# A change to a kernel

A Trainium2 kernel in Tile for eight cores. Each change is traced through the code before it is run; then its result is given, and at the end why.

## The inputs

From the reference program:

~~~python
D_MODEL = 2048
BATCH = 1
SEQ = 256
DEPTH = 1
BRANCH_WIDTH = 1024
N_BRANCH = 3
DIL_PAIRS = ((128, 1), (512, 4), (2048, 16))
N_DIL_GROUPS = 3
A_HEADS = 8
A_HEAD_DIM = 128
HY_BANDS = 16
HY_EMB_DIM = 1 + 2 * HY_BANDS
HY_FFN = 64
HY_ORDER = 2
HY_SHORT = 3
HY_TARGET = 1e-2
HY_FAST_PCT = 0.3
HY_SLOW_PCT = 1.5
C_HEADS = 8
C_QK_DIM = 64
C_V_DIM = 128
Q_BLOCK = 128
N_BUCKETS = 32
REL_MAX_DIST = 1024
N_BIAS_HEADS = N_DIL_GROUPS * A_HEADS + C_HEADS
NORM_EPS = 1e-6
NEG = -1e30
A_QKV_COLS = N_DIL_GROUPS * 3 * A_HEADS * A_HEAD_DIM
B_IN_COLS = (HY_ORDER + 1) * BRANCH_WIDTH
C_QKV_COLS = 2 * 2 * C_HEADS * C_QK_DIM + C_HEADS * C_V_DIM
MERGE_COLS = N_BRANCH * D_MODEL
COL_SIZES = (A_QKV_COLS, BRANCH_WIDTH, B_IN_COLS, BRANCH_WIDTH, C_QKV_COLS, BRANCH_WIDTH, MERGE_COLS)
IN_COLS = int(sum(COL_SIZES))
SPLITS = [int(s) for s in np.cumsum(COL_SIZES)[:-1]]
kernel_name = "hybrid_dilated_hyena_diffattn_encoder"
_drawn_inputs = setup_float32
def setup_float32(seed: int = 0) -> dict:
    key = jax.random.key(0)
    ks = jax.random.split(key, 20)
    f32 = jnp.float32
    nrm = lambda k, shape, s: jax.random.normal(k, shape, f32) * s
    return {
        "x": nrm(ks[0], (BATCH, SEQ, D_MODEL), 1.0),
        "norm_g": 1.0 + nrm(ks[1], (DEPTH, D_MODEL), 0.02),
        "final_g": 1.0 + nrm(ks[2], (D_MODEL,), 0.02),
        "w_in": nrm(ks[3], (DEPTH, D_MODEL, IN_COLS), D_MODEL ** -0.5),
        "merge_b": nrm(ks[4], (DEPTH, N_BRANCH, D_MODEL), 0.02),
        "rel_bias": nrm(ks[5], (N_BUCKETS, N_BIAS_HEADS), 0.2),
        "hy_conv": nrm(ks[6], (DEPTH, HY_SHORT, B_IN_COLS), HY_SHORT ** -0.5),
        "hy_w1": nrm(ks[7], (DEPTH, HY_EMB_DIM, HY_FFN), HY_EMB_DIM ** -0.5),
        "hy_b1": nrm(ks[8], (DEPTH, HY_FFN), 0.1),
        "hy_freq": 1.0 + nrm(ks[9], (DEPTH, 2, HY_FFN), 0.05),
        "hy_w2": nrm(ks[10], (DEPTH, HY_FFN, HY_FFN), HY_FFN ** -0.5),
        "hy_b2": nrm(ks[11], (DEPTH, HY_FFN), 0.1),
        "hy_w3": nrm(ks[12], (DEPTH, HY_FFN, HY_ORDER * 2 * BRANCH_WIDTH), 0.05 * HY_FFN ** -0.5),
        "hy_skip": nrm(ks[13], (DEPTH, HY_ORDER, BRANCH_WIDTH), 0.5),
        "diff_lam": nrm(ks[14], (DEPTH, 4, C_QK_DIM), 0.1),
        "diff_g": 1.0 + nrm(ks[15], (DEPTH, C_V_DIM), 0.02),
        "w_proj": nrm(ks[16], (DEPTH, N_BRANCH, BRANCH_WIDTH, D_MODEL), BRANCH_WIDTH ** -0.5),
        "w_out": nrm(ks[17], (DEPTH, D_MODEL, D_MODEL), D_MODEL ** -0.5),
    }
def setup_float32(seed=0):
    import zlib
    import numpy as np
    out = dict(_drawn_inputs(seed))
    spreads = {}
    factors = {'norm_g': 4.696,
     'final_g': 7.653,
     'merge_b': 8.0,
     'hy_b1': 8.0,
     'hy_freq': 8.0,
     'hy_b2': 8.0,
     'diff_g': 64.0,
     'rel_bias': 3.768}
    for name, (base, spread) in spreads.items():
        noise = np.random.default_rng([zlib.crc32(name.encode()), seed]).standard_normal(out[name].shape)
        drawn = base * np.exp(spread * noise) if base else spread * noise
        out[name] = __import__('jax').numpy.asarray(drawn.astype(out[name].dtype))
    for name, factor in factors.items():
        out[name] = (out[name] * factor).astype(out[name].dtype)
    return out
def setup_inputs():
    return {k: jnp.asarray(v).astype(jnp.bfloat16) for k, v in setup_float32(0).items()}
~~~

## The kernel

This version passes the check below.

~~~python
import math
import numpy as np
import ml_dtypes
import concourse.bass as bass
import concourse.tile as tile
from concourse import mybir
from concourse.masks import make_identity
from concourse.libnrt import PhysicalAddress
from concourse.replica_groups import get_dma_mask_from_physical, logical_to_physical_core_id
F32 = mybir.dt.float32
BF16 = mybir.dt.bfloat16
F16 = mybir.dt.float16
I32 = mybir.dt.int32
ALU = mybir.AluOpType
ACTF = mybir.ActivationFunctionType
AX = mybir.AxisListType
S = 256
D = 2048
KT = 16
EPS = 1e-6
NEG = -1e30
def input_shard_spec():
    ax = ("core_a", "core_b", "hbm")
    return {
        "merge_b": (None, None, ax),
        "hy_skip": (None, None, ax),
        "w_proj": (None, None, None, ax),
        "w_out": (None, None, ax),
    }
def _bf(a):
    return np.ascontiguousarray(a).astype(ml_dtypes.bfloat16)
def _t5_bucket(rel):
    nb = 16
    max_exact = 8
    ret = (rel > 0).astype(np.int32) * nb
    n = np.abs(rel)
    nf = np.maximum(n, 1).astype(np.float32)
    large = max_exact + (
        np.log(nf / np.float32(max_exact)) / np.float32(math.log(1024 / max_exact)) * np.float32(nb - max_exact)
    ).astype(np.int32)
    large = np.minimum(large, nb - 1)
    return ret + np.where(n < max_exact, n, large)
def _constants():
    c = {}
    t = np.arange(S).reshape(128, 2)
    ang = 2 * np.pi * t[:, :, None] * (np.arange(128) + 0.5) / 512.0
    c["ft"] = _bf(np.stack([np.cos(ang), -np.sin(ang)], axis=2))
    c["gi"] = _bf(np.stack([np.cos(ang), -np.sin(ang)], axis=2).transpose(3, 1, 2, 0) / 256.0)
    tl = np.linspace(0.0, 1.0, S, dtype=np.float32)[:, None]
    w = np.float32(2.0 * math.pi) * np.arange(S, dtype=np.float32)[:, None] / np.float32(S)
    fb = np.linspace(1e-4, 15, 16, dtype=np.float32)[None]
    z = np.concatenate([tl, np.cos(fb * w), -np.sin(fb * w)], axis=-1).astype(np.float32)
    parts, left = [], np.ascontiguousarray(z.T)
    for _ in range(3):
        parts.append(_bf(left))
        left = left - parts[-1].astype(np.float32)
    c["zfeat"] = np.concatenate(parts, axis=0)
    maxd = math.log(1e-2) / 0.3
    mind = math.log(1e-2) / 1.5
    deltas = np.linspace(mind, maxd, 1024, dtype=np.float32)
    decay = np.exp(-tl * np.abs(deltas)[None]).astype(np.float32)
    c["decay"] = np.ascontiguousarray(decay.reshape(128, 2, 1024))
    rel = 255 - np.arange(512)
    bk = _t5_bucket(rel)
    oh = np.zeros((32, 512), np.float32)
    oh[bk, np.arange(512)] = 1
    oh[:, 511] = 0
    c["onehot"] = _bf(oh)
    i = np.arange(S)[:, None]
    j = np.arange(S)[None, :]
    m0 = np.where(np.abs(i - j) <= 64, 0.0, NEG)
    c["mk0"] = _bf(m0.reshape(2, 128, 256).transpose(1, 0, 2)[:, :, ::-1])
    p = np.arange(128)[:, None]
    jr = np.arange(16)[None, :]
    md = [np.where((p + jr + 1) % d == 0, 0.0, NEG) for d in (4, 16)]
    c["mkd"] = _bf(np.stack(md, axis=1))
    return c
def kernel(tc: tile.TileContext, ins: dict, outs: list) -> None:
    nc = tc.nc
    x, norm_g, final_g, w_in = ins["x"], ins["norm_g"], ins["final_g"], ins["w_in"]
    out = outs[0]
    cst = {n: nc.inline_tensor(a, name="c_" + n) for n, a in _constants().items()}
    groups = [list(range(8))]
    SC = 1.0 / math.sqrt(128.0)
    def mm(o, l, r, st, sp):
        return nc.tensor.matmul(o, lhsT=l, rhs=r, start=st, stop=sp)
    from contextlib import ExitStack
    with ExitStack() as ctx:
        cp = ctx.enter_context(tc.tile_pool(name="cp", bufs=1))
        wk = ctx.enter_context(tc.tile_pool(name="wk", bufs=2))
        w1_ = ctx.enter_context(tc.tile_pool(name="wk1", bufs=1))
        wp_ = ctx.enter_context(tc.tile_pool(name="ww", bufs=5))
        x_ = ctx.enter_context(tc.tile_pool(name="xx", bufs=2))
        pp = ctx.enter_context(tc.psum_pool(name="pp", bufs=3))
        pt = ctx.enter_context(tc.psum_pool(name="pt", bufs=3))
        pl = ctx.enter_context(tc.psum_pool(name="pl", bufs=1))
        dr = ctx.enter_context(tc.tile_pool(name="dr", bufs=1, space=bass.MemoryType.DRAM))
        def T(shape, dt, name):
            return cp.tile(shape, dt, name=name)
        def W(name, shape=(128, KT, 256), dt=BF16):
            return wp_.tile(list(shape), dt, name=name, tag="w")
        def PT(name):
            return pt.tile([128, 512], F32, name=name, tag="t")
        def PP(name):
            return pp.tile([128, 512], F32, name=name, tag="p")
        def after(dma, ins):
            tc.add_manual_dep(
                dma.ins,
                ins.ins.name,
                mybir.DependencyInfo(mybir.DependencyClass.Sync, mybir.DependencyReason.DATA),
                reason="exchange first",
            )
        ctx.enter_context(tc.manual_schedule())
        xt = x_.tile([128, 2, 2048], BF16, name="xt", tag="x")
        ident2 = T([128, 128], BF16, "ident2")
        for tt in range(2):
            for hh in range(2):
                nc.sync.dma_start(
                    out=xt[:, tt, hh * 1024 : hh * 1024 + 1024],
                    in_=x[0, tt * 128 : tt * 128 + 128, hh * 1024 : hh * 1024 + 1024],
                )
        warm = T([128, 1], F32, "warm")
        nc.vector.memset(warm[:], 0.0)
        wz = T([128, 256], BF16, "wz")
        nc.vector.memset(wz[:], 0.0)
        warm_ps = PP("warm")
        def keep_warm(n):
            for _ in range(n):
                mm(warm_ps[:, 0:256], wz[:, 0:128], wz[:], True, True)
        keep_warm(12)
        vrow = T([16, 128], BF16, "vrow")
        hrow = T([4, 64], BF16, "hrow")
        ident = ident2[:]
        nc.scalar.dma_start(out=vrow[:], in_=norm_g[0].rearrange("(a b) -> a b", b=128))
        nc.scalar.dma_start(out=hrow[0:1, :], in_=ins["hy_b1"][:, :])
        nc.scalar.dma_start(out=hrow[1:2, :], in_=ins["hy_b2"][:, :])
        nc.scalar.dma_start(out=hrow[2:4, :], in_=ins["hy_freq"][0])
        nc.scalar.activation(warm[:], warm[:], ACTF.Sqrt)
        make_identity(nc, ident)
        pidg = nc.gpsimd.partition_id()
        pid = nc.sync.partition_id()
        w_r = w_in[0].rearrange("(kt p) c -> p kt c", p=128)
        def load_unit(name, col, stride, eng=None, p=None, n=8, behind=None):
            t = W(name)
            for k in range(0, KT, n):
                d = (eng or nc.sync).dma_start(
                    out=t[:, k : k + n, :],
                    in_=w_r[:, k : k + n, bass.ds((pid if p is None else p) * stride + col, 256)],
                )
                if behind is not None and k == 0:
                    after(d, behind)
            return t
        w1u = [load_unit("w1u0", 10240, 1024, nc.gpsimd, pidg, 4)]
        tab = T([32, 4], BF16, "tab")
        with nc.allow_non_contiguous_dma(reason="tiny table"):
            nc.gpsimd.dma_start(
                out=tab[:], in_=ins["rel_bias"].rearrange("b (g h) -> b g h", h=8)[:, :, bass.ds(pidg, 1)]
            )
        mhalf = T([128, 2], F32, "mhalf")
        nc.vector.memset(mhalf[:], -0.5)
        eps16 = T([128, 16], F32, "eps16")
        nc.vector.memset(eps16[:], EPS / 16)
        cq = T([128, 2, 256], F16, "cq")
        nc.vector.memset(cq[:], 0.0)
        finall_i = [T([128, 8, 130], I32, f"finall{t}") for t in range(2)]
        for t in finall_i:
            nc.vector.memset(t[:], 0)
        identh = T([128, 128], F16, "identh")
        nc.vector.tensor_copy(identh[:], ident)
        ssq = T([128, 2, 3], F32, "ssq")
        nc.vector.memset(ssq[:, :, 2:3], EPS)
        snd = [T([128, 8, 256], F16, f"snd{i}") for i in range(2)]
        rc = [T([128, 8, 256], F16, f"rc{i}") for i in range(2)]
        br = [T([128, 256], BF16, f"br{n}") for n in range(3)]
        allbr = [T([128, 8, 256], BF16, f"allbr{n}") for n in range(3)]
        yT = [T([128, n], BF16, f"yT{i}") for i, n in enumerate((256, 128, 128))]
        yall = [T([128, 8, n], BF16, f"yall{i}") for i, n in enumerate((256, 128, 128))]
        fin_i = [T([128, 130], I32, f"fin{t}") for t in range(2)]
        cc = ctx.enter_context(
            tc.collective(
                replica_groups=groups,
                shared_outs=[t[:] for t in rc + allbr + yall + finall_i],
                sems=10,
            )
        )
        def gather(dst, src, sem):
            inc = cc.remote_dma_broadcast_einops(dst, src, remote_sem=sem, repeat="R p f -> S p R f")
            cc.wait_inc(sem, inc, acquire=[dst])
        def gather_to_first(dst, src, sem):
            for arm in tc.SwitchCoreId([mybir.EngineType.Pool], n=128):
                rank = arm.logical % 8
                chip = [logical_to_physical_core_id(arm.logical - rank + r, arm.node_id_4) for r in range(8)]
                masks = [get_dma_mask_from_physical(c, chip[0]) for c in chip]
                to = PhysicalAddress.from_phys(chip[0], node_id=arm.node_id_4)
                cc.remote_dma(
                    dst[:, rank, :], src, remote_sem=sem, pid=to.pnc, routing_id=to.rid, dma_engine_mask=masks[rank]
                )
                if rank == 0:
                    cc.wait_inc(sem, sum(m.bit_count() for m in masks), acquire=[dst])
        def a2a(i):
            inc = cc.remote_dma_broadcast_einops(
                rc[i][:], snd[i][:], remote_sem=cc.sems[i], rearrange="R p S f -> S p R f"
            )
            cc.wait_inc(cc.sems[i], inc, acquire=[rc[i][:]])
        rstd = T([128, 2], F32, "rstd")
        ss2 = T([128, 2], F32, "ss2")
        def sq_act(tt, lo, hi, i):
            junk = wk.tile([128, 1024], BF16, name="junk", tag="junk")
            nc.scalar.activation(
                junk[:, 0 : hi - lo], xt[:, tt, lo:hi], ACTF.Square, scale=D**-0.5, accum_out=ssq[:, tt, i : i + 1]
            )
        def sq_dve(tt, lo, hi, i, init=0.0):
            junk_v = wk.tile([128, 1024], BF16, name="junkv", tag="junkv")
            return nc.vector.tensor_tensor_reduce(
                junk_v[:, 0 : hi - lo], xt[:, tt, lo:hi], xt[:, tt, lo:hi], 1.0 / D, init, ALU.mult, ALU.add,
                ssq[:, tt, i : i + 1],
            )
        def rsqrt(dst, src):
            nc.gpsimd.tensor_tensor(dst, src, mhalf[:, 0 : src.shape[1]], op=ALU.pow)
        TWO_PI = 2 * math.pi
        MAGIC = 1.5 * 2.0**23
        def sin_layer(ps, bcol, fcol, dst):
            a = w1_.tile([64, 256], F32, name="sina", tag="s1")
            nc.vector.tensor_scalar(a[:], ps, hvf[:, bcol : bcol + 1], hvf[:, fcol : fcol + 1], op0=ALU.add, op1=ALU.mult)
            n = w1_.tile([64, 256], F32, name="sinn", tag="s2")
            nc.vector.tensor_scalar(n[:], a[:], 1.0 / TWO_PI, MAGIC, op0=ALU.mult, op1=ALU.add)
            nc.vector.tensor_scalar_add(n[:], n[:], -MAGIC)
            nc.vector.scalar_tensor_tensor(a[:], n[:], -TWO_PI, a[:], op0=ALU.mult, op1=ALU.add)
            nc.vector.tensor_scalar(a[:], a[:], math.pi - 1e-6, -(math.pi - 1e-6), op0=ALU.min, op1=ALU.max)
            nc.scalar.activation(dst, a[:], ACTF.Sin)
        vps = PP("vps")
        vps_b = vps[:].bitcast(BF16)
        nc.tensor.transpose(vps_b[:, 0:16], vrow[:], ident[0:16, 0:16])
        vcol = T([128, 16], F32, "vcol")
        nc.vector.tensor_scalar_mul(vcol[:], vps_b[:, 0:16], 0.125)
        hU = x_.tile([128, KT, 256], F16, name="hU", tag="x")
        hT = [T([128, 4, 256], F16, f"hT{c}") for c in range(4)]
        xl = pl.tile([128, 1024], F32, name="xl", tag="l")
        xp = [PT(f"xt{c}")[:] for c in range(3)] + [xl[:, 0:512]]
        xp = [p.bitcast(BF16).rearrange("p (a b) -> p a b", a=8) for p in xp]
        def flip_x(tt, hh):
            for a in range(8):
                kt = hh * 8 + a
                nc.tensor.transpose(xp[tt * 2 + hh][:, a, :], xt[:, tt, kt * 128 : kt * 128 + 128], ident)
        def evict_u(c, tt, act=False):
            sl = slice(tt * 128, tt * 128 + 128)
            src = xp[tt * 2 + c // 2][:, c % 2 * 4 : c % 2 * 4 + 4, :]
            if act:
                for a in range(4):
                    kt = c * 4 + a
                    nc.scalar.activation(hU[:, kt, sl], src[:, a, :], ACTF.Copy, scale=vcol[:, kt : kt + 1])
            else:
                g_ = vcol[:, c * 4 : c * 4 + 4].unsqueeze(2).to_broadcast([128, 4, 128])
                return nc.vector.tensor_tensor(hU[:, c * 4 : c * 4 + 4, sl], src, g_, op=ALU.mult)
        for tt in range(2):
            for hh in range(2):
                flip_x(tt, hh)
        keep_warm(2)
        sq_act(0, 0, 1024, 0)
        sq_act(0, 1024, 2048, 1)
        evict_u(2, 0, True)
        evict_u(3, 0, True)
        onehot = T([32, 512], BF16, "onehot")
        nc.scalar.dma_start(out=onehot[:], in_=cst["onehot"][:])
        w1b = T([99, 64], BF16, "w1b")
        for i in range(3):
            nc.scalar.dma_start(out=w1b[i * 33 : i * 33 + 33, :], in_=ins["hy_w1"][0])
        zf = T([99, 256], BF16, "zf")
        nc.scalar.dma_start(out=zf[:], in_=cst["zfeat"][:])
        evict_u(0, 0)
        evict_u(1, 0)
        first_unit = evict_u(0, 1)
        evict_u(1, 1)
        evict_u(2, 1)
        evict_u(3, 1)
        sq_act(1, 0, 1024, 0)
        sq_dve(1, 1024, 2048, 1)
        nc.vector.reduce_sum(ss2[:], ssq[:], axis=AX.X)
        nc.scalar.activation(ss2[:], ss2[:], ACTF.Sqrt)
        nc.vector.reciprocal(rstd[:], ss2[:])
        nc.vector.tensor_scalar_mul(rstd[:], rstd[:], 8.0)
        rhl = T([128, 2, 2], BF16, "rhl")
        nc.vector.tensor_copy(rhl[:, 0], rstd[:])
        nc.vector.tensor_sub(rhl[:, 1], rstd[:], rhl[:, 0])
        w1u.append(load_unit("w1u1", 10240 + 256, 1024, behind=first_unit))
        w1u.append(load_unit("w1u2", 10240 + 512, 1024))
        w2b = T([64, 64], BF16, "w2b")
        nc.sync.dma_start(out=w2b[:], in_=ins["hy_w2"][0])
        w3b = T([64, 4, 128], BF16, "w3b")
        nc.sync.dma_start(
            out=w3b[:], in_=ins["hy_w3"][0].rearrange("f (q c) -> f q c", q=4)[:, :, bass.ds(pid * 128, 128)]
        )
        decay = T([128, 2, 128], F32, "decay")
        nc.sync.dma_start(out=decay[:], in_=cst["decay"][:, :, bass.ds(pid * 128, 128)])
        w1u.append(load_unit("w1u3", 10240 + 768, 1024))
        ft = T([128, 2, 2, 128], BF16, "ft")
        nc.sync.dma_start(out=ft[:], in_=cst["ft"][:])
        gi = T([128, 2, 2, 128], BF16, "gi")
        first = [PP("pblk") for _ in range(2)]
        for kt in range(KT):
            for j in range(2):
                mm(first[j][:, 0:256], w1u[0][:, kt, j * 128 : j * 128 + 128], hU[:, kt, :], kt == 0, kt == KT - 1)
        rbc = T([128, 256], F32, "rbc")
        def spread_rstd():
            for tt in range(2):
                for i in range(2):
                    mm(
                        xl[:, 512 + tt * 128 : 640 + tt * 128], rhl[:, i, tt : tt + 1].to_broadcast([128, 128]), ident,
                        i == 0, i == 1,
                    )
            nc.scalar.copy(rbc[:], xl[:, 512:768])
            for c in range(2):
                b1.evict(c, first[c][:, 0:256])
        def normalize(c, eng):
            eng.tensor_mul(hT[c][:], hU[:, c * 4 : c * 4 + 4, :], rbc[:].unsqueeze(1).to_broadcast([128, 4, 256]))
        w2u = [load_unit("w2u0", 0, 1024)]
        nc.sync.dma_start(out=gi[:], in_=cst["gi"][:])
        w2u.append(load_unit("w2u1", 256, 1024))
        def chunk(ps, w, raw=False, between=None):
            for kt in range(KT):
                if kt == 8 and between is not None:
                    between()
                mm(ps, w[:, kt, :], hU[:, kt, :] if raw else hT[kt // 4][:, kt % 4, :], kt == 0, kt == KT - 1)
        class Block:
            def __init__(self, units, dst, raw):
                self.units, self.dst, self.raw = units, dst, raw
            def evict(self, c, src):
                if self.raw:
                    self.last = nc.vector.tensor_mul(self.dst[:, c, :], src, rbc[:])
                else:
                    self.last = nc.scalar.copy(self.dst[:, c, :], src)
            def run(self, c, between=None):
                ps = PP("pblk")
                h = c % 2
                src = ps[:, 0:256]
                chunk(src, self.units[c // 2][:, :, h * 128 : h * 128 + 128], self.raw, between)
                self.evict(c, src)
        b1 = Block(w1u, snd[0], True)
        b1.run(2, spread_rstd)
        hid1 = T([64, 256], F32, "hid1")
        fps1 = PT("fps")
        mm(fps1[0:64, 0:256], w1b[:], zf[:], True, True)
        bps = PT("bps")
        mm(bps[0:4, :], tab[:], onehot[:], True, True)
        bvec = T([4, 512], BF16, "bvec")
        nc.vector.tensor_scalar_mul(bvec[:], bps[0:4, :], 1.0 / SC)
        bdr = dr.tile([4, 512], BF16, name="bdr")
        nc.gpsimd.dma_start(out=bdr[:], in_=bvec[:])
        normalize(2, nc.gpsimd)
        bias = T([128, 4, 2, 256], BF16, "bias")
        bd = bdr[:]
        for qr in range(2):
            nc.gpsimd.dma_start(
                out=bias[:, :, qr, :],
                in_=bass.AP(bd.tensor, bd.offset + 128 * qr, [[1, 128], [512, 4], [1, 256]]),
            )
        vrow2 = T([16, 128], BF16, "vrow2")
        nc.gpsimd.dma_start(out=vrow2[0:6, :], in_=ins["merge_b"][0].rearrange("n (h b) -> (n h) b", b=128))
        nc.gpsimd.dma_start(
            out=vrow2[6:15, :],
            in_=ins["hy_conv"][0].rearrange("j (s c) -> (j s) c", s=3)[:, bass.ds(pidg * 128, 128)],
        )
        nc.gpsimd.dma_start(out=vrow2[15:16, :], in_=ins["diff_g"][:, :])
        skipb = T([128, 2, 128], BF16, "skipb")
        nc.gpsimd.dma_start(out=skipb[:], in_=ins["hy_skip"][0].partition_broadcast(128))
        dlam = T([128, 4, 64], BF16, "dlam")
        nc.gpsimd.dma_start(out=dlam[:], in_=ins["diff_lam"][0].partition_broadcast(128))
        mk0 = T([128, 2, 256], BF16, "mk0")
        mkd = T([128, 2, 16], BF16, "mkd")
        nc.gpsimd.dma_start(out=mk0[:], in_=cst["mk0"][:])
        nc.gpsimd.dma_start(out=mkd[:], in_=cst["mkd"][:])
        hvf = T([64, 4], F32, "hvf")
        hps_ = pl.tile([128, 1024], F32, name="hvps", tag="l")
        nc.tensor.transpose(hps_[:].bitcast(BF16)[0:64, 0:4], hrow[:], ident[0:4, 0:4])
        nc.vector.tensor_copy(hvf[:], hps_[:].bitcast(BF16)[0:64, 0:4])
        sin_layer(fps1[0:64, 0:256], 0, 2, hid1[:])
        b1.run(3)
        b1.run(4)
        hid1s = T([64, 2, 256], BF16, "hid1s")
        nc.vector.tensor_copy(hid1s[:, 0], hid1[:])
        nc.vector.tensor_sub(hid1s[:, 1], hid1[:], hid1s[:, 0])
        hid2 = T([64, 256], BF16, "hid2")
        fps = PT("fps")
        for i in range(2):
            mm(fps[0:64, 0:256], w2b[:], hid1s[:, i], i == 0, i == 1)
        sin_layer(fps[0:64, 0:256], 1, 3, hid2[:])
        b1.run(5)
        normalize(0, nc.vector)
        normalize(3, nc.gpsimd)
        b1.run(6)
        normalize(1, nc.vector)
        b1.run(7)
        a2a(0)
        hsd = T([128, 2, 2, 2, 128], BF16, "hsd")
        for tt in range(2):
            hps = PT("hps")
            mm(hps[:], hid2[:, tt::2], w3b[:].rearrange("f q c -> f (q c)"), True, True)
            hd = w1_.tile([128, 4, 128], F32, name="hd")
            nc.vector.tensor_mul(
                hd[:],
                hps[:].rearrange("p (q c) -> p q c", q=4),
                decay[:, tt : tt + 1, :].to_broadcast([128, 4, 128]),
            )
            hdv = hd[:].rearrange("p (o d) c -> p o d c", d=2)
            nc.vector.tensor_add(hsd[:, tt, 0], hdv[:, :, 0, :], hdv[:, :, 1, :])
            nc.vector.tensor_sub(hsd[:, tt, 1], hdv[:, :, 0, :], hdv[:, :, 1, :])
        vps = PT("vps2")
        vps_b = vps[:].bitcast(BF16)
        nc.tensor.transpose(vps_b[:, 0:16], vrow2[:], ident[0:16, 0:16])
        vcol2 = T([128, 16], F32, "vcol2")
        nc.vector.tensor_copy(vcol2[:], vps_b[:, 0:16])
        mb05 = T([128, 6], F32, "mb05")
        nc.vector.tensor_scalar_mul(mb05[:], vcol2[:, 0:6], 0.5)
        dg04 = T([128, 1], F32, "dg04")
        nc.vector.tensor_scalar_mul(dg04[:], vcol2[:, 15:16], 0.4)
        w2u += [load_unit(f"w2u{c}", c * 256, 1024, behind=b1.last) for c in range(2, 4)]
        b2 = Block(w2u, snd[1], False)
        b2.run(0)
        kr = T([128, 2, 2, 128], F32, "kr")
        ki = T([128, 2, 2, 128], F32, "ki")
        for ri, dst in ((0, kr), (1, ki)):
            kps = PT("kps")
            for ph in range(2):
                mm(
                    kps[:, ph * 256 : ph * 256 + 256], ft[:, ph, ri, :], hsd[:, ph, ri].rearrange("p o c -> p (o c)"),
                    True, True,
                )
            ke = w1_.tile([128, 256], F32, name="ke")
            if ri == 0:
                nc.vector.tensor_add(ke[:], kps[:, 0:256], skipb[:].rearrange("p o c -> p (o c)"))
            else:
                nc.scalar.copy(ke[:], kps[:, 0:256])
            nc.vector.tensor_add(dst[:, 0].rearrange("p o c -> p (o c)"), ke[:], kps[:, 256:512])
            nc.vector.tensor_sub(dst[:, 1].rearrange("p o c -> p (o c)"), ke[:], kps[:, 256:512])
        lj = w1_.tile([128, 2, 64], F32, name="lj")
        lsum = T([128, 2], F32, "lsum")
        dl = dlam[:].rearrange("p (a b) c -> p a b c", b=2)
        nc.vector.tensor_mul(lj[:], dl[:, :, 0, :], dl[:, :, 1, :])
        nc.vector.reduce_sum(lsum[:], lj[:], axis=AX.X)
        lexp = T([128, 2], F32, "lexp")
        nc.scalar.activation(lexp[:], lsum[:], ACTF.Exp)
        nlam = T([128, 1], F32, "nlam")
        nc.vector.tensor_sub(nlam[:], lexp[:, 1:2], lexp[:, 0:1])
        nc.vector.tensor_scalar_add(nlam[:], nlam[:], -(0.8 - 0.6))
        nc.vector.tensor_add(bias[:, 0], bias[:, 0], mk0[:])
        for g in range(2):
            bv_ = bias[:, 1 + g].rearrange("p t (b k) -> p (t b) k", k=16)
            nc.vector.tensor_tensor(bv_, bv_, mkd[:, g : g + 1, :].to_broadcast([128, 32, 16]), op=ALU.add)
        wl = W("wl")
        nc.sync.dma_start(out=wl[:, :, 128:256], in_=w_r[:, :, bass.ds(pid * 128 + 8192, 128)])
        nc.sync.dma_start(out=wl[:, :, 0:128], in_=w_r[:, :, bass.ds(pid * 128 + 9216, 128)])
        wm = {1: load_unit("w_m1", 18432 + 2048, 256)}
        u = T([128, 3, 256], F32, "u")
        def short_conv(s, pool):
            def wc(j):
                return vcol2[:, 6 + j * 3 + s : 7 + j * 3 + s]
            v_ = rc[0][:, s, :]
            nc.scalar.activation(u[:, s], v_, ACTF.Copy, scale=wc(1))
            for j, to, of in ((0, slice(1, 256), slice(0, 255)), (2, slice(0, 255), slice(1, 256))):
                if pool:
                    tap = wk.tile([128, 255], F32, name="tap")
                    nc.scalar.activation(tap[:], v_[:, of], ACTF.Copy, scale=wc(j))
                    nc.gpsimd.tensor_add(u[:, s, to], u[:, s, to], tap[:])
                else:
                    nc.vector.scalar_tensor_tensor(u[:, s, to], v_[:, of], wc(j), u[:, s, to], op0=ALU.mult, op1=ALU.add)
        def hy_a(zin):
            tps = PT("tps")
            tb = tps[:].bitcast(BF16)
            for tt in range(2):
                nc.tensor.transpose(tb[:, tt * 128 : tt * 128 + 128], zin[:, tt * 128 : tt * 128 + 128], ident)
            zt = wk.tile([128, 2, 128], BF16, name="zt")
            nc.vector.tensor_copy(zt[:], tb[:, 0:256].rearrange("p (a b) -> p a b", a=2))
            return zt
        def hy_b(o, zt):
            zps = PT("zps")
            for j in range(4):
                mm(zps[:, j * 128 : j * 128 + 128], ft[:, j // 2, j % 2, :], zt[:, j // 2, :], True, True)
            ze = w1_.tile([128, 256], F32, name="ze")
            nc.scalar.copy(ze[:], zps[:, 0:256])
            xs_ = w1_.tile([128, 2, 2, 128], F32, name="xs_")
            for n, op in ((0, ALU.add), (1, ALU.subtract)):
                nc.vector.tensor_tensor(xs_[:, n].rearrange("p r c -> p (r c)"), ze[:], zps[:, 256:512], op=op)
            pa = w1_.tile([128, 2, 2, 128], F32, name="pa_")
            pb = w1_.tile([128, 2, 2, 128], F32, name="pb_")
            for dst, k_ in ((pa, kr), (pb, ki)):
                nc.vector.tensor_mul(dst[:], xs_[:], k_[:, :, o : o + 1, :].to_broadcast([128, 2, 2, 128]))
            ys_ = w1_.tile([128, 2, 2, 128], F32, name="ys_")
            nc.vector.tensor_sub(ys_[:, :, 0], pa[:, :, 0], pb[:, :, 1])
            nc.vector.tensor_add(ys_[:, :, 1], pa[:, :, 1], pb[:, :, 0])
            yf = wk.tile([128, 2, 2, 128], BF16, name="yf")
            nc.vector.tensor_add(yf[:, 0], ys_[:, 0], ys_[:, 1])
            nc.vector.tensor_sub(yf[:, 1], ys_[:, 0], ys_[:, 1])
            return yf
        def hy_c(yf):
            yps = PT("yps")
            for ph in range(2):
                for ri in range(2):
                    mm(yps[:, ph * 128 : ph * 128 + 128], yf[:, ph, ri, :], gi[:, ph, ri, :], ri == 0, ri == 1)
            return yps
        def by_phase(a):
            return a.rearrange("p (s h) -> p h s", h=2)
        def silu2(dst, src, pool=False):
            t_ = wk.tile([128, 256], F32, name="silt", tag="silt")
            nc.scalar.activation(t_[:], src, ACTF.Tanh, scale=0.5)
            if pool:
                nc.gpsimd.tensor_mul(t_[:], t_[:], src)
                nc.gpsimd.tensor_add(dst, t_[:], src)
            else:
                nc.vector.scalar_tensor_tensor(dst, t_[:], 1.0, src, op0=ALU.add, op1=ALU.mult)
        sg = T([128, 3, 256], F32, "sg")
        def to_tokens(src, dst, name, act=False):
            tps = PT(name)
            tb = tps[:].bitcast(F16)
            for tt in range(2):
                nc.tensor.transpose(tb[:, tt * 128 : tt * 128 + 128], src[:, tt * 128 : tt * 128 + 128], identh[:])
            (nc.scalar.copy if act else nc.vector.tensor_copy)(dst, tb[:, 0:256].rearrange("p (a b) -> p a b", a=2))
        vt = T([128, 4, 2, 128], F16, "vt")
        ec, dgc, ea, dga = [], [], [], []
        c_lps = []
        c_pl = pl.tile([128, 1024], F32, name="lpsc", tag="l")
        def c_logits(qt):
            lps = c_pl[:, qt * 512 : qt * 512 + 512]
            for c in range(2):
                mm(lps[:, c * 256 : c * 256 + 256], cq[:, c, qt * 128 : qt * 128 + 128], rc[0][:, 5, :], True, True)
            c_lps.append(lps)
        def c_exp(qt):
            lps = c_lps[qt]
            nmx = wk.tile([128, 2], F32, name="nmxc")
            lsb = wk.tile([128, 2, 256], F32, name="lsbc", tag="lsb")
            e = T([128, 2, 256], F16, f"ec{qt}")
            sm = T([128, 2], F32, f"smc{qt}")
            for c in range(2):
                nc.vector.tensor_tensor_reduce(
                    lsb[:, c], lps[:, c * 256 : c * 256 + 256], bias[:, 3, qt, ::-1], -SC, 3.0e38, ALU.add, ALU.min,
                    nmx[:, c : c + 1],
                )
                nc.scalar.activation(
                    e[:, c], lsb[:, c], ACTF.Exp, bias=nmx[:, c : c + 1], scale=-1.0, accum_out=sm[:, c : c + 1]
                )
            ec.append((e, sm))
        def c_diag(qt):
            e, sm = ec[qt]
            rs = wk.tile([128, 2], F32, name="rsc")
            nc.vector.reciprocal(rs[:], sm[:])
            dg = T([128, 2, 128], F16, f"dgc{qt}")
            nc.vector.tensor_scalar_mul(dg[:, 0], ident, rs[:, 0:1])
            nc.vector.tensor_scalar(dg[:, 1], ident, rs[:, 1:2], nlam[:], op0=ALU.mult, op1=ALU.mult)
            dgc.append(dg)
        def a_logits(qt):
            lps = pl.tile([128, 1024], F32, name="lps", tag="l")
            for g in range(3):
                mm(
                    lps[:, g * 256 : g * 256 + 256],
                    rc[1][:, g * 3, qt * 128 : qt * 128 + 128],
                    rc[1][:, g * 3 + 1, :],
                    True,
                    True,
                )
            nmx = wk.tile([128, 1], F32, name="nmx")
            lsb = wk.tile([128, 3, 256], F32, name="lsba", tag="lsb")
            nc.vector.tensor_tensor_reduce(
                lsb[:], lps[:, 0:768].rearrange("p (g k) -> p g k", g=3), bias[:, 0:3, qt, ::-1], -SC, 3.0e38,
                ALU.add, ALU.min, nmx[:],
            )
            e = T([128, 768], F16, f"ea{qt}")
            sm = wk.tile([128, 1], F32, name="sm")
            nc.scalar.activation(
                e[:], lsb[:].rearrange("p g k -> p (g k)"), ACTF.Exp, bias=nmx[:], scale=-1.0, accum_out=sm[:]
            )
            rs = wk.tile([128, 1], F32, name="rs")
            nc.vector.reciprocal(rs[:], sm[:])
            dg = T([128, 128], F16, f"dga{qt}")
            nc.vector.tensor_scalar_mul(dg[:], ident, rs[:])
            ea.append(e)
            dga.append(dg)
        b2.run(1)
        for c in range(2):
            sl = slice(c * 64, c * 64 + 64)
            nc.vector.tensor_scalar_mul(cq[sl, c, :], rc[0][sl, 4, :], 0.125 / SC)
        short_conv(0, False)
        short_conv(1, True)
        zb = T([128, 256], BF16, "zb0")
        nc.vector.tensor_copy(zb[:].rearrange("p (h s) -> p h s", h=2), by_phase(u[:, 0]))
        b2.run(2)
        to_tokens(rc[0][:, 6, :], vt[:, 3], "cvt", act=True)
        c_logits(0)
        c_logits(1)
        zt = hy_a(zb)
        c_exp(0)
        c_exp(1)
        c_diag(0)
        c_diag(1)
        b2.run(3)
        yf = hy_b(0, zt)
        silu2(sg[:, 2], rc[0][:, 7, :], True)
        short_conv(2, True)
        silu2(sg[:, 1], rc[0][:, 3, :], True)
        b2.run(4)
        tp = PT("ctp")
        for kt in range(2):
            for qt in range(2):
                for c in range(2):
                    mm(
                        tp[:, kt * 256 + qt * 128 : kt * 256 + qt * 128 + 128],
                        ec[qt][0][:, c, kt * 128 : kt * 128 + 128],
                        dgc[qt][:, c],
                        c == 0,
                        c == 1,
                    )
        aT = T([128, 2, 256], F16, "aT")
        nc.scalar.copy(aT[:].rearrange("p a b -> p (a b)"), tp[:])
        b2.run(5)
        ops = PT("ops")
        for qt in range(2):
            for kt in range(2):
                mm(ops[:, qt * 128 : qt * 128 + 128], aT[:, kt, qt * 128 : qt * 128 + 128], vt[:, 3, kt, :], kt == 0, kt == 1)
        cs = wk.tile([128, 2], F32, name="cs")
        for qt in range(2):
            junk2 = wk.tile([128, 128], F32, name="junk2", tag="junk")
            nc.scalar.activation(
                junk2[:], ops[:, qt * 128 : qt * 128 + 128], ACTF.Square, scale=128.0**-0.5, accum_out=cs[:, qt : qt + 1]
            )
        nc.vector.tensor_scalar_add(cs[:], cs[:], EPS)
        cr = wk.tile([128, 2], F32, name="cr")
        rsqrt(cr[:], cs[:])
        yps = hy_c(yf)
        z1 = T([128, 256], BF16, "z1")
        nc.vector.tensor_mul(
            z1[:].rearrange("p (h s) -> p h s", h=2), yps[:, 0:256].rearrange("p (h s) -> p h s", h=2), by_phase(u[:, 1])
        )
        b2.run(6)
        con = T([128, 2, 128], BF16, "con")
        for qt in range(2):
            nc.vector.tensor_scalar_mul(con[:, qt], ops[:, qt * 128 : qt * 128 + 128], cr[:, qt : qt + 1])
        zt = hy_a(z1)
        cops = PT("cops")
        cob = cops[:].bitcast(BF16)
        for qt in range(2):
            nc.tensor.transpose(cob[:, qt * 128 : qt * 128 + 128], con[:, qt], ident)
        nc.vector.scalar_tensor_tensor(br[2][:], cob[:, 0:256], dg04[:], sg[:, 2], op0=ALU.mult, op1=ALU.mult)
        gather(allbr[2][:], br[2][:], cc.sems[4])
        b2.run(7)
        a2a(1)
        wm[2] = load_unit("w_m2", 18432 + 2 * 2048, 256, behind=b2.last)
        wp12 = x_.tile([128, 2, 8, 256], BF16, name="w_p12", tag="x")
        wp = {1: wp12[:, 0], 2: wp12[:, 1]}
        for n in (1, 2):
            nc.sync.dma_start(out=wp[n], in_=ins["w_proj"][0, n].rearrange("(r p) c -> p r c", p=128))
        yf = hy_b(1, zt)
        ps = PP("pv2")
        for tt in range(2):
            for kt in range(KT):
                mm(
                    ps[:, tt * 128 : tt * 128 + 128],
                    hT[kt // 4][:, kt % 4, tt * 128 : tt * 128 + 128],
                    wl[:, kt, 128:256],
                    kt == 0,
                    kt == KT - 1,
                )
        nc.scalar.copy(vt[:, 2].rearrange("p a b -> p (a b)"), ps[:, 0:256])
        ps = PP("pag")
        chunk(ps[:, 0:256], wl[:, :, 0:128])
        yps = hy_c(yf)
        z2 = T([128, 256], F32, "z2")
        nc.vector.tensor_mul(
            by_phase(z2[:]), yps[:, 0:256].rearrange("p (h s) -> p h s", h=2), by_phase(u[:, 2])
        )
        b_done = nc.vector.scalar_tensor_tensor(br[1][:], z2[:], 0.5, sg[:, 1], op0=ALU.mult, op1=ALU.mult)
        gather(allbr[1][:], br[1][:], cc.sems[3])
        wm[0] = load_unit("w_m0", 18432, 256, behind=b_done)
        wp[0] = W("w_p0", (128, 8, 256))
        nc.sync.dma_start(out=wp[0][:], in_=ins["w_proj"][0, 0].rearrange("(r p) c -> p r c", p=128))
        fgb = T([128, 256], BF16, "fgb")
        nc.sync.dma_start(out=fgb[:], in_=final_g[bass.ds(pid * 256, 256)].partition_broadcast(128))
        xsl = T([128, 2, 256], BF16, "xsl")
        nc.sync.dma_start(
            out=xsl[:], in_=x[0].rearrange("(t p) d -> p t d", p=128)[:, :, bass.ds(pid * 256, 256)]
        )
        silu2(sg[:, 0], ps[:, 0:256])
        tg = T([128, 3, 2, 256], F16, "tg")
        def merge(n, h, t0=0, nt=256):
            ps = PP("pm")
            for kt in range(KT):
                mm(
                    ps[:, 0:nt],
                    wm[n][:, kt, h * 128 : h * 128 + 128],
                    hT[kt // 4][:, kt % 4, t0 : t0 + nt],
                    kt == 0,
                    kt == KT - 1,
                )
            nc.scalar.activation(
                tg[:, n, h, t0 : t0 + nt], ps[:, 0:nt], ACTF.Tanh, bias=mb05[:, n * 2 + h : n * 2 + h + 1], scale=0.5
            )
        acc = T([128, 2, 256], F32, "acc")
        def proj(n, h, t0=0, nt=256):
            ps = PP("pbr")
            for r in range(8):
                mm(ps[:, 0:nt], wp[n][:, r, h * 128 : h * 128 + 128], allbr[n][:, r, t0 : t0 + nt], r == 0, r == 7)
            return ps
        to_tokens(rc[1][:, 2, :], vt[:, 0], "v0t")
        to_tokens(rc[1][:, 5, :], vt[:, 1], "v1t")
        a_logits(0)
        merge(1, 0)
        a_logits(1)
        merge(1, 1)
        merge(2, 0)
        pTa = [T([128, 2, 256], F16, f"pTa{g}") for g in range(3)]
        for g in range(3):
            tp = PT("ptp")
            for kt in range(2):
                for qt in range(2):
                    mm(
                        tp[:, kt * 256 + qt * 128 : kt * 256 + qt * 128 + 128],
                        ea[qt][:, g * 256 + kt * 128 : g * 256 + kt * 128 + 128],
                        dga[qt][:],
                        True,
                        True,
                    )
            if g == 1:
                nc.scalar.copy(pTa[g][:].rearrange("p a b -> p (a b)"), tp[:])
            else:
                nc.vector.tensor_copy(pTa[g][:].rearrange("p a b -> p (a b)"), tp[:])
        merge(2, 1)
        aps = PT("aps")
        i_ = 0
        for g in range(3):
            for kt in range(2):
                mm(aps[:, 0:256], vt[:, g, kt, :], pTa[g][:, kt, :], i_ == 0, i_ == 5)
                i_ += 1
        a_done = nc.vector.scalar_tensor_tensor(br[0][:], aps[:, 0:256], 0.5, sg[:, 0], op0=ALU.mult, op1=ALU.mult)
        gather(allbr[0][:], br[0][:], cc.sems[2])
        wo = x_.tile([128, KT, 256], BF16, name="w_o", tag="x")
        d = nc.sync.dma_start(out=wo[:], in_=ins["w_out"][0].rearrange("(r p) c -> p r c", p=128))
        after(d, a_done)
        def last_branch(h, t0, dst):
            ps = proj(0, h, t0, 128)
            tmp = wk.tile([128, 128], F32, name="tmpy")
            nc.vector.scalar_tensor_tensor(
                tmp[:], tg[:, 0, h, t0 : t0 + 128], 1.0, ps[:, 0:128], op0=ALU.add, op1=ALU.mult
            )
            nc.vector.tensor_add(dst, acc[:, h, t0 : t0 + 128], tmp[:])
        def bc_branches(t0):
            sl = slice(t0, t0 + 128)
            for h in range(2):
                ps = proj(1, h, t0, 128)
                nc.vector.scalar_tensor_tensor(
                    acc[:, h, sl], tg[:, 1, h, sl], 1.0, ps[:, 0:128], op0=ALU.add, op1=ALU.mult
                )
            for h in range(2):
                ps = proj(2, h, t0, 128)
                tmp = wk.tile([128, 128], F32, name="tmpy")
                nc.vector.scalar_tensor_tensor(tmp[:], tg[:, 2, h, sl], 1.0, ps[:, 0:128], op0=ALU.add, op1=ALU.mult)
                nc.vector.tensor_add(acc[:, h, sl], acc[:, h, sl], tmp[:])
        bc_branches(0)
        for h in range(2):
            merge(0, h, 0, 128)
        for h in range(2):
            last_branch(h, 0, yT[0][:, h * 128 : h * 128 + 128])
        gather(yall[0][:], yT[0][:], cc.sems[5])
        bc_branches(128)
        for h in range(2):
            merge(0, h, 128, 128)
            last_branch(h, 128, yT[1 + h][:])
            gather(yall[1 + h][:], yT[1 + h][:], cc.sems[6 + h])
        fr = T([128, 2], F32, "fr")
        fs = T([128, 2], F32, "fs")
        nc.scalar.activation(fs[:, 0:1], eps16[:, 0:1], ACTF.Sqrt)
        for tt in range(2):
            pso = [PP("po") for _ in range(2)]
            for h in range(2):
                for q in range(2):
                    for r in range(8):
                        lhs = yall[0][:, r, h * 128 : h * 128 + 128] if tt == 0 else yall[1 + h][:, r, :]
                        mm(
                            pso[q][:, 0:128],
                            lhs,
                            wo[:, 2 * r + h, q * 128 : q * 128 + 128],
                            h == 0 and r == 0,
                            h == 1 and r == 7,
                        )
            for q in range(2):
                of = wk.tile([128, 128], F32, name="of")
                nc.vector.scalar_tensor_tensor(
                    of[:], pso[q][:, 0:128], 0.5, xsl[:, tt, q * 128 : q * 128 + 128], op0=ALU.mult, op1=ALU.add
                )
                junk3 = wk.tile([128, 128], F32, name="junk3", tag="junk3")
                nc.scalar.activation(
                    junk3[:], of[:], ACTF.Square, scale=D**-0.5, accum_out=fin_i[tt][:, 128 + q : 129 + q].bitcast(F32)
                )
                nc.vector.tensor_mul(
                    fin_i[tt][:, q * 64 : q * 64 + 64].bitcast(BF16), of[:], fgb[:, q * 128 : q * 128 + 128]
                )
            gather_to_first(finall_i[tt][:], fin_i[tt][:], cc.sems[8 + tt])
        for tt in range(2):
            junk4 = wk.tile([128, 16], F32, name="junk4", tag="junk4")
            nc.vector.tensor_tensor_reduce(
                junk4[:].rearrange("p (r t) -> p r t", t=2), finall_i[tt][:, :, 128:130].bitcast(F32),
                eps16[:].rearrange("p (r t) -> p r t", t=2), 1.0, 0.0, ALU.add, ALU.add, fs[:, tt : tt + 1],
            )
            nc.scalar.activation(fr[:, tt : tt + 1], fs[:, tt : tt + 1], ACTF.Sqrt)
            nc.vector.reciprocal(fr[:, tt : tt + 1], fr[:, tt : tt + 1])
            ot = W(f"ot{tt}", (128, 8, 256))
            f_ = fr[:, tt : tt + 1]
            pieces = ((6, 8, nc.scalar), (0, 2, nc.sync), (2, 4, nc.sync), (4, 6, nc.sync))
            for lo, hi, eng in pieces:
                sl = slice(lo, hi)
                src = finall_i[tt][:, sl, 0:128].bitcast(BF16)
                if eng is nc.scalar:
                    nc.scalar.activation(ot[:, sl], src, ACTF.Copy, scale=f_)
                else:
                    nc.vector.tensor_scalar_mul(ot[:, sl], src, f_)
                eng.dma_start(
                    out=out[0, tt * 128 : tt * 128 + 128, lo * 256 : hi * 256],
                    in_=ot[:, sl].rearrange("p r c -> p (r c)"),
                )
~~~

## The check

Each version is built for the chip and then run in the instruction-level simulator with its race detector on. The run must end, and the outputs must be finite and agree with the reference within bounds. A version can fail by a data race, a semaphore race, a deadlock, NaN or inf, wrong values, a read of memory that it has not written, or a refusal by the build. The simulator fills memory that was never written with NaN and refuses most reads of bytes that still belong to an earlier tile. Tile gives a tile its slot at its first write; tiles of one tag take their slots in the order in which the code first writes them, while other ready work may be reordered; a deadlock over slots is found when the kernel is built. The race detector takes semaphore waits and drains, with what follows from them, as order. Queue order serves between TensorE's matmuls and transposes, except in the row-tile case below; on another engine it does not order a compute instruction's write after an earlier compute instruction's read, whatever the distance. It also counts as data races, when nothing orders them, two engines on one PSUM bank and 32-partition quadrant, reads included; two matmuls from different row tiles of one tiling mode into one bank and quadrant; and two Pool instructions in which different Q7 cores both read or both write the same 16 partitions, the cores being counted from each operand's start partition. A wait on an engine's compute instruction covers its earlier compute instructions. Most reads of SBUF or PSUM bytes last written under another tensor's name are refused, padding included.

## Change 1, to the kernel above

~~~diff
--- before.py
+++ after.py
@@ -282,7 +282,7 @@
         rhl = T([128, 2, 2], BF16, "rhl")
         nc.vector.tensor_copy(rhl[:, 0], rstd[:])
         nc.vector.tensor_sub(rhl[:, 1], rstd[:], rhl[:, 0])
-        w1u.append(load_unit("w1u1", 10240 + 256, 1024, behind=first_unit))
+        w1u.append(load_unit("w1u1", 10240 + 256, 1024, n=4, behind=first_unit))
         w1u.append(load_unit("w1u2", 10240 + 512, 1024))
         w2b = T([64, 64], BF16, "w2b")
         nc.sync.dma_start(out=w2b[:], in_=ins["hy_w2"][0])
@@ -293,8 +293,6 @@
         decay = T([128, 2, 128], F32, "decay")
         nc.sync.dma_start(out=decay[:], in_=cst["decay"][:, :, bass.ds(pid * 128, 128)])
         w1u.append(load_unit("w1u3", 10240 + 768, 1024))
-        ft = T([128, 2, 2, 128], BF16, "ft")
-        nc.sync.dma_start(out=ft[:], in_=cst["ft"][:])
         gi = T([128, 2, 2, 128], BF16, "gi")
         first = [PP("pblk") for _ in range(2)]
         for kt in range(KT):
@@ -313,9 +311,6 @@
                 b1.evict(c, first[c][:, 0:256])
         def normalize(c, eng):
             eng.tensor_mul(hT[c][:], hU[:, c * 4 : c * 4 + 4, :], rbc[:].unsqueeze(1).to_broadcast([128, 4, 256]))
-        w2u = [load_unit("w2u0", 0, 1024)]
-        nc.sync.dma_start(out=gi[:], in_=cst["gi"][:])
-        w2u.append(load_unit("w2u1", 256, 1024))
         def chunk(ps, w, raw=False, between=None):
             for kt in range(KT):
                 if kt == 8 and between is not None:
@@ -336,17 +331,12 @@
                 chunk(src, self.units[c // 2][:, :, h * 128 : h * 128 + 128], self.raw, between)
                 self.evict(c, src)
         b1 = Block(w1u, snd[0], True)
-        b1.run(2, spread_rstd)
-        hid1 = T([64, 256], F32, "hid1")
-        fps1 = PT("fps")
-        mm(fps1[0:64, 0:256], w1b[:], zf[:], True, True)
         bps = PT("bps")
         mm(bps[0:4, :], tab[:], onehot[:], True, True)
         bvec = T([4, 512], BF16, "bvec")
         nc.vector.tensor_scalar_mul(bvec[:], bps[0:4, :], 1.0 / SC)
         bdr = dr.tile([4, 512], BF16, name="bdr")
         nc.gpsimd.dma_start(out=bdr[:], in_=bvec[:])
-        normalize(2, nc.gpsimd)
         bias = T([128, 4, 2, 256], BF16, "bias")
         bd = bdr[:]
         for qr in range(2):
@@ -369,13 +359,25 @@
         mkd = T([128, 2, 16], BF16, "mkd")
         nc.gpsimd.dma_start(out=mk0[:], in_=cst["mk0"][:])
         nc.gpsimd.dma_start(out=mkd[:], in_=cst["mkd"][:])
+        b1.run(2, spread_rstd)
+        normalize(2, nc.gpsimd)
+        hid1 = T([64, 256], F32, "hid1")
+        fps1 = PT("fps")
+        mm(fps1[0:64, 0:256], w1b[:], zf[:], True, True)
         hvf = T([64, 4], F32, "hvf")
         hps_ = pl.tile([128, 1024], F32, name="hvps", tag="l")
         nc.tensor.transpose(hps_[:].bitcast(BF16)[0:64, 0:4], hrow[:], ident[0:4, 0:4])
         nc.vector.tensor_copy(hvf[:], hps_[:].bitcast(BF16)[0:64, 0:4])
         sin_layer(fps1[0:64, 0:256], 0, 2, hid1[:])
         b1.run(3)
+        w2u = [load_unit("w2u0", 0, 1024, behind=b1.last)]
+        ft = T([128, 2, 2, 128], BF16, "ft")
+        nc.sync.dma_start(out=ft[:], in_=cst["ft"][:])
+        nc.sync.dma_start(out=gi[:], in_=cst["gi"][:])
+        w2u.append(load_unit("w2u1", 256, 1024))
+        normalize(0, nc.vector)
         b1.run(4)
+        b1.run(5)
         hid1s = T([64, 2, 256], BF16, "hid1s")
         nc.vector.tensor_copy(hid1s[:, 0], hid1[:])
         nc.vector.tensor_sub(hid1s[:, 1], hid1[:], hid1s[:, 0])
@@ -384,26 +386,9 @@
         for i in range(2):
             mm(fps[0:64, 0:256], w2b[:], hid1s[:, i], i == 0, i == 1)
         sin_layer(fps[0:64, 0:256], 1, 3, hid2[:])
-        b1.run(5)
-        normalize(0, nc.vector)
+        normalize(1, nc.vector)
         normalize(3, nc.gpsimd)
         b1.run(6)
-        normalize(1, nc.vector)
-        b1.run(7)
-        a2a(0)
-        hsd = T([128, 2, 2, 2, 128], BF16, "hsd")
-        for tt in range(2):
-            hps = PT("hps")
-            mm(hps[:], hid2[:, tt::2], w3b[:].rearrange("f q c -> f (q c)"), True, True)
-            hd = w1_.tile([128, 4, 128], F32, name="hd")
-            nc.vector.tensor_mul(
-                hd[:],
-                hps[:].rearrange("p (q c) -> p q c", q=4),
-                decay[:, tt : tt + 1, :].to_broadcast([128, 4, 128]),
-            )
-            hdv = hd[:].rearrange("p (o d) c -> p o d c", d=2)
-            nc.vector.tensor_add(hsd[:, tt, 0], hdv[:, :, 0, :], hdv[:, :, 1, :])
-            nc.vector.tensor_sub(hsd[:, tt, 1], hdv[:, :, 0, :], hdv[:, :, 1, :])
         vps = PT("vps2")
         vps_b = vps[:].bitcast(BF16)
         nc.tensor.transpose(vps_b[:, 0:16], vrow2[:], ident[0:16, 0:16])
@@ -413,25 +398,6 @@
         nc.vector.tensor_scalar_mul(mb05[:], vcol2[:, 0:6], 0.5)
         dg04 = T([128, 1], F32, "dg04")
         nc.vector.tensor_scalar_mul(dg04[:], vcol2[:, 15:16], 0.4)
-        w2u += [load_unit(f"w2u{c}", c * 256, 1024, behind=b1.last) for c in range(2, 4)]
-        b2 = Block(w2u, snd[1], False)
-        b2.run(0)
-        kr = T([128, 2, 2, 128], F32, "kr")
-        ki = T([128, 2, 2, 128], F32, "ki")
-        for ri, dst in ((0, kr), (1, ki)):
-            kps = PT("kps")
-            for ph in range(2):
-                mm(
-                    kps[:, ph * 256 : ph * 256 + 256], ft[:, ph, ri, :], hsd[:, ph, ri].rearrange("p o c -> p (o c)"),
-                    True, True,
-                )
-            ke = w1_.tile([128, 256], F32, name="ke")
-            if ri == 0:
-                nc.vector.tensor_add(ke[:], kps[:, 0:256], skipb[:].rearrange("p o c -> p (o c)"))
-            else:
-                nc.scalar.copy(ke[:], kps[:, 0:256])
-            nc.vector.tensor_add(dst[:, 0].rearrange("p o c -> p (o c)"), ke[:], kps[:, 256:512])
-            nc.vector.tensor_sub(dst[:, 1].rearrange("p o c -> p (o c)"), ke[:], kps[:, 256:512])
         lj = w1_.tile([128, 2, 64], F32, name="lj")
         lsum = T([128, 2], F32, "lsum")
         dl = dlam[:].rearrange("p (a b) c -> p a b c", b=2)
@@ -446,6 +412,44 @@
         for g in range(2):
             bv_ = bias[:, 1 + g].rearrange("p t (b k) -> p (t b) k", k=16)
             nc.vector.tensor_tensor(bv_, bv_, mkd[:, g : g + 1, :].to_broadcast([128, 32, 16]), op=ALU.add)
+        hsd = T([128, 2, 2, 2, 128], BF16, "hsd")
+        hpss = []
+        def filter_out():
+            for tt in range(2):
+                hpss.append(PT("hps"))
+                mm(hpss[tt][:], hid2[:, tt::2], w3b[:].rearrange("f q c -> f (q c)"), True, True)
+        b1.run(7, filter_out)
+        a2a(0)
+        for tt in range(2):
+            hps = hpss[tt]
+            hd = w1_.tile([128, 4, 128], F32, name="hd")
+            nc.vector.tensor_mul(
+                hd[:],
+                hps[:].rearrange("p (q c) -> p q c", q=4),
+                decay[:, tt : tt + 1, :].to_broadcast([128, 4, 128]),
+            )
+            hdv = hd[:].rearrange("p (o d) c -> p o d c", d=2)
+            hs_op = nc.vector.tensor_add(hsd[:, tt, 0], hdv[:, :, 0, :], hdv[:, :, 1, :])
+            nc.vector.tensor_sub(hsd[:, tt, 1], hdv[:, :, 0, :], hdv[:, :, 1, :])
+        w2u += [load_unit(f"w2u{c}", c * 256, 1024, behind=hs_op) for c in range(2, 4)]
+        b2 = Block(w2u, snd[1], False)
+        b2.run(0)
+        kr = T([128, 2, 2, 128], F32, "kr")
+        ki = T([128, 2, 2, 128], F32, "ki")
+        for ri, dst in ((0, kr), (1, ki)):
+            kps = PT("kps")
+            for ph in range(2):
+                mm(
+                    kps[:, ph * 256 : ph * 256 + 256], ft[:, ph, ri, :], hsd[:, ph, ri].rearrange("p o c -> p (o c)"),
+                    True, True,
+                )
+            ke = w1_.tile([128, 256], F32, name="ke")
+            if ri == 0:
+                nc.vector.tensor_add(ke[:], kps[:, 0:256], skipb[:].rearrange("p o c -> p (o c)"))
+            else:
+                nc.scalar.copy(ke[:], kps[:, 0:256])
+            nc.vector.tensor_add(dst[:, 0].rearrange("p o c -> p (o c)"), ke[:], kps[:, 256:512])
+            nc.vector.tensor_sub(dst[:, 1].rearrange("p o c -> p (o c)"), ke[:], kps[:, 256:512])
         wl = W("wl")
         nc.sync.dma_start(out=wl[:, :, 128:256], in_=w_r[:, :, bass.ds(pid * 128 + 8192, 128)])
         nc.sync.dma_start(out=wl[:, :, 0:128], in_=w_r[:, :, bass.ds(pid * 128 + 9216, 128)])
~~~

### Trace

1. Hunks, in order.
 - w1u1 is loaded with `n=4`: four DMAs instead of two, tag "w".
 - The `ft` tile and its load leave the place after w1u3.
 - The loads w2u0, gi and w2u1 leave the place before `chunk`.
 - The bps/bvec/bdr/bias group and the small Pool loads now precede `b1.run(2, spread_rstd)`; normalize(2) and fps1 follow it.
 - w2u0 (`behind=b1.last`), ft, gi and w2u1 now follow b1.run(3). normalize(0) and run(5) move earlier.
 - normalize(1) now stands before run(6). run(7), a2a(0) and hsd are removed there.
 - w2u2/w2u3, b2.run(0) and kr/ki are removed from before the lambda and bias arithmetic.
 - After that arithmetic: `filter_out` inside run(7), a2a(0), the hsd loop, w2u2/w2u3 behind `hs_op`, b2.run(0), kr/ki.

2. w1u1. `range(0, 16, 4)` gives k = 0, 4, 8, 12, each writing `t[:, k : k + 4, :]`, so all 16 rows are filled. Only k = 0 carries the edge to `first_unit`. Could the other three land too early? w1u0 to w1u3 and w2u0 are the first five "w" tiles in five slots, so w1u1's slot has no earlier owner. Nothing is overwritten. The edge affects timing only.

3. "w" tag order. First writes run w1u0, w1u1, w1u2, w1u3, w2u0, w2u1, w2u2, w2u3, wl, w_m1, as before.
 - w2u0 takes the fifth, unused slot.
 - w2u1 takes w1u0's slot. Its readers are the `first[j]` matmuls, which precede run(2).
 - w2u2 takes w1u1's slot, read by run(2) and run(3); w2u3 takes w1u2's, read by run(4) and run(5).
 - wl takes w1u3's, read by run(6) and run(7). All of these are written before wl.
 
 No load waits for a reader that needs that same load.

4. Can the SP queue block itself? w2u0 waits on `b1.last`, then the evict of chunk 3. Chunk 3 reads w1u1, whose DMAs are issued earlier on SP. The DVE work ahead of that evict is bvec (tab from the Pool queue, onehot from the ACT queue), run(2)'s evicts and the first sin_layer (zf, w1b, hrow, all on the ACT queue). None needs a later SP load. Then w2u2 waits on `hs_op`, which needs hps and decay. hps needs hid2 and w3b. w3b and decay are issued before w1u3. hid2 needs w2b, also earlier. No cycle forms.

5. Is `b1.last` defined and the right object at w2u0? `self.last` is set in evict for raw blocks, first inside `spread_rstd` for c = 0, 1, then in run(2) and run(3). `after` uses `ins.ins.name`, and `nc.vector.tensor_mul` returns such an instruction, as `hs_op` does from `tensor_add`. `hs_op` is bound after both trips of the tt loop, to trip 1's add. The name is live at its use.

6. PSUM tag "p", three slots, first written in the order warm, vps, first[0], first[1], run(2), run(3), run(4). run(3) needs first[0]'s evict, which is traced within run(2) at kt = 8. The bps group does not use this tag. first[0] and first[1] stay pending while bps runs on PE, but in other banks.

7. PSUM tag "t", three slots. xt0, xt1, xt2 hold 0, 1, 2. New order: bps 0, fps1 1, fps 2, vps2 0, hps 1, hps 2, kps 0, kps 1.
 - bps needs xt0's evictions, all traced before w1u1.
 - vps2 needs bvec's read of bps. hps[0] needs sin_layer's first `tensor_scalar` on fps1. hps[1] needs the second one's on fps.
 - kps needs vcol2's copy, then hpss[0]'s multiply.
 
 Both hps tiles are live together across the end of run(7), with nothing else of this tag between. Each is 512 fp32, one full bank, so no reader shares a bank with a different writer.

8. Tag "l", one slot: xl, then hvps. xl is last read by `nc.scalar.copy(rbc[:], xl[:, 512:768])` within run(2). hvps is written after run(2), so the slot passes in order.

9. `filter_out` in the middle of run(7). At kt == 8, PE issues two K = 64 matmuls into hps banks while ps's group is open in a "p" bank. By the Trainium skill's PSUM page, a first matmul clears written bits only in its own bank and quadrants, so ps's partial sum at kt 0..7 survives and kt 8..15 accumulate. PE waits there for hid2, the ACT Sin of the second sin_layer. DVE work ahead of that Sin ends with `tensor_scalar(... min, max)`, which needs fps, and fps needs hid1s and w2b. Nothing there awaits run(7). Operands start at partition 0, one row position; banks differ in any case.

10. The names moved. `hvf` is written before its first sin_layer. `hid1` is created before sin_layer; hid1s after it. `rbc` is written in spread_rstd before normalize(2). `hU` is complete by the evict_u calls and keeps its "x" slot until wo. hT[0] and hT[1] on DVE, hT[2] and hT[3] on Pool, are all written before b2.run(0). `ft` and `gi` are loaded before kps, hy_b and hy_c read them.

11. Lambda and bias arithmetic ahead of a2a(0). dlam, mk0, mkd and both bias pieces come from Pool-queue DMAs written above run(2), so each DVE read has its writer earlier. The bdr round trip keeps its lines: the DRAM tile write, then the AP on `bd.tensor`. Whether Tile tracks that raw AP to the tile is not shown in the edit, but the pair's order and form are unaltered: the write stands before both reads on the same queue, and the AP uses the tile's tensor and offset. skipb, loaded there too, is read in ke afterwards. vrow2's sixteen rows (0:6, 6:15, 15:16) are loaded before vps2's transpose.

12. Does Pool stall dangerously? Its order is now bdr and bias DMAs, small loads, normalize(2), normalize(3), a2a(0). The bdr DMA awaits bvec on DVE, which awaits bps on PE, which awaits tab (Pool, earlier) and onehot (ACT). Closed without a loop. normalize(2) and normalize(3) write distinct tiles and start at partition 0, so each Q7 core keeps its own sixteen partitions.

13. a2a(0) sends snd[0] after run(7)'s evict, all eight chunks 0..7 written. It still uses cc.sems[0] once, and its first readers of rc[0] come later (`cq`, short_conv). The number of remote increments does not change. The w1_ tiles hd, ke, lj have one slot each and follow their old users; hd's second trip waits for both reads of the first. No tile is added, so space is unchanged.

14. Weighing. No missing writer, ring of waits, shared bank or altered formula was found; the arithmetic is the same, only reordered. The riskiest new access is the pair of filter matmuls within run(7)'s open group, closed by `hpss.append(PT("hps"))`, which gives them their own banks, and by the reads of fps1 and fps in sin_layer that free those slots. What remains is unseen behaviour of the scheduler. The forecast is that the version passes.

Verdict before the run: it passes the check (chance of passing: 88 in 100).

### Result

The version passed the check.

## Why change 1 passed

A near version read memory that it had not written, or went out of bounds:

~~~text
concourse.bass_interp.WorkerFailure: Worker process crashed during simulation: 1 (exit code 1), 2 (exit code 1), 3 (exit code 1), 4 (exit code 1), 5 (exit code 1), 6 (exit code 1), 7 (exit code 1), 8 (exit code 1)
Worker 1 raised RuntimeError: Attempt to read data for sbuf tensor rbc_340 (id: 62) accessed memory that's uninitialized
(The other workers' errors are in this exception's `raised`, and on stderr.)
~~~

From that version to this one:

~~~diff
--- before.py
+++ after.py
@@ -360,6 +360,6 @@
         nc.gpsimd.dma_start(out=mk0[:], in_=cst["mk0"][:])
         nc.gpsimd.dma_start(out=mkd[:], in_=cst["mkd"][:])
+        b1.run(2, spread_rstd)
         normalize(2, nc.gpsimd)
-        b1.run(2, spread_rstd)
         hid1 = T([64, 256], F32, "hid1")
         fps1 = PT("fps")
~~~

The fragile place is the new order of `rbc`. `rbc = T([128, 256], F32, "rbc")` only names the tile. Its sole writer is `nc.scalar.copy(rbc[:], xl[:, 512:768])`, inside `spread_rstd`, which is emitted only when `b1.run(2, spread_rstd)` reaches `kt == 8`. The change moves both that call and `normalize(2, nc.gpsimd)`, whose multiply reads `rbc[:]`.

In this version `b1.run(2, spread_rstd)` stands first, so the copy precedes every reader, among them the evicts of chunks 0 and 1 after it in `spread_rstd`, chunk 2's own evict and `normalize`. Tile can then make each read wait for the copy.

The near version differs only in swapping those two lines. There `normalize(2, nc.gpsimd)` comes before any write of `rbc`, so the read has no earlier writer to wait for. Its run stopped with "sbuf tensor rbc_340 (id: 62) accessed memory that's uninitialized". The message names the tensor but not the reader; that multiply is the only reader of `rbc` that the swap puts ahead of its writer, since every evict that reads `rbc` is still issued after the copy.

The deciding rule comes from the code's order and the message: a tile's writer must be issued before its first read.

The trace in hindsight. The forecast was right. Step 10 decided it: "`rbc` is written in spread_rstd before normalize(2)" is exactly the order that the near version breaks. Step 14 ranked the filter matmuls within run(7) as riskiest; the swapped pair was closer to failing. Step 11 left open whether Tile tracks the raw access pattern on `bd.tensor` and leaned on "the same queue", which the Trainium skill's DMA page does not accept as order between a write and a dependent read. The pass shows that the detector found no race there; the mechanism stays unprinted, and the pass settles nothing about it on the chip.

To carry over. When a call that takes a callback is moved, list the tiles that the callback writes, here `rbc` among them, and check that every reader of those writes is still issued after the call.
